# A change to a kernel

A Trainium2 kernel in raw Bass. Each change is traced through the code before it is run; then its result is given, and at the end why.

## The inputs

From the reference program:

~~~python
D_MODEL = 2048
BATCH = 1
SEQ = 256
DEPTH = 1
CHUNK = 64
HEAD_DIM = 128
N_MIX_HEADS = D_MODEL // HEAD_DIM
SB_HEADS = N_MIX_HEADS // 2
RET_HEADS = N_MIX_HEADS - SB_HEADS
SB_WIDTH = SB_HEADS * HEAD_DIM
RET_WIDTH = RET_HEADS * HEAD_DIM
MIX_WIDTH = SB_WIDTH + RET_WIDTH
IN_WIDTH = 3 * SB_WIDTH + 4 * RET_WIDTH
Q_BLOCK = 128
ROPE_THETA = 10000.0
PEER_HEADS = 8
PEER_KEYS = 128
PEER_EXPERTS = PEER_KEYS * PEER_KEYS
PEER_KEY_DIM = 256
PEER_HALF = PEER_KEY_DIM // 2
PEER_TOPK = 16
PEER_TOKEN_BLOCK = 128
LN_EPS = 1e-5
NORM_EPS = 1e-6
DEEPNORM_ALPHA = (2.0 * DEPTH) ** 0.25
DEEPNORM_BETA = (8.0 * DEPTH) ** -0.25
kernel_name = 'hybrid_sb_retention_peer_block'
_drawn_inputs = setup_inputs
def setup_inputs(seed: int = 0) -> dict:
    key = jax.random.key(seed)
    ks = jax.random.split(key, 14)
    f32 = jnp.float32
    def nrm(k, shape, scale):
        return scale * jax.random.normal(k, shape, f32)
    return {
        'x': jax.random.normal(ks[0], (BATCH, SEQ, D_MODEL), f32),
        'w_in': nrm(ks[1], (DEPTH, D_MODEL, IN_WIDTH), D_MODEL ** -0.5),
        'sb_norm_w': 1.0 + nrm(ks[2], (DEPTH, SB_WIDTH), 0.02),
        'ret_norm_w': 1.0 + nrm(ks[3], (DEPTH, RET_WIDTH), 0.02),
        'w_out': nrm(ks[4], (DEPTH, MIX_WIDTH, D_MODEL), DEEPNORM_BETA * MIX_WIDTH ** -0.5),
        'ln1_w': 1.0 + nrm(ks[5], (DEPTH, D_MODEL), 0.02),
        'ln1_b': nrm(ks[6], (DEPTH, D_MODEL), 0.02),
        'w_pq': nrm(ks[7], (DEPTH, D_MODEL, PEER_HEADS * PEER_KEY_DIM), D_MODEL ** -0.5),
        'sub_keys': nrm(ks[8], (DEPTH, PEER_HEADS, 2, PEER_KEYS, PEER_HALF), PEER_HALF ** -0.5),
        'expert_u': nrm(ks[9], (DEPTH, PEER_EXPERTS, D_MODEL), D_MODEL ** -0.5),
        'expert_v': nrm(ks[10], (DEPTH, PEER_EXPERTS, D_MODEL), DEEPNORM_BETA),
        'ln2_w': 1.0 + nrm(ks[11], (DEPTH, D_MODEL), 0.02),
        'ln2_b': nrm(ks[12], (DEPTH, D_MODEL), 0.02),
    }
def setup_inputs(seed=0):
    import zlib
    import numpy as np
    out = dict(_drawn_inputs(seed))
    spreads = {}
    factors = {'ret_norm_w': 3.145, 'ln2_w': 8.46, 'ln2_b': 8.457, 'sb_norm_w': 2.842}
    for name, (base, spread) in spreads.items():
        noise = np.random.default_rng([zlib.crc32(name.encode()), seed]).standard_normal(out[name].shape)
        drawn = base * np.exp(spread * noise) if base else spread * noise
        out[name] = __import__('jax').numpy.asarray(drawn.astype(out[name].dtype))
    for name, factor in factors.items():
        out[name] = (out[name] * factor).astype(out[name].dtype)
    return out
~~~

## The kernel

This version passes the check below. Parts that the changes do not touch are left out, as marked.

~~~python
from contextlib import ExitStack
import numpy as np
import concourse.bass as bass
from concourse import mybir
P = 128
SEQ, D = 256, 2048
TB = SEQ // P
KT = D // P
HD = 128
SBH, RTH = 8, 8
INW = 3 * SBH * HD + 4 * RTH * HD
CHUNK = 64
PH, PKEYS, TOPK = 8, 128, 16
SETS = 2 * PH
EXPERTS = PKEYS * PKEYS
NT = EXPERTS // P
COLS = 512
# ... lines 18 to 22 left out
G_IN, G_OUT, G_PQ = INW // COLS, D // COLS, D // COLS
Q_OUT = G_IN * KT
Q_PQ = Q_OUT + G_OUT * KT
Q_U = Q_PQ + G_PQ * KT
Q_V = Q_U + NT * 4
RAWS, SPLITS = 4, 4
PAIRS = NT // 2
PAIRS_A = 26
SOFT = TB * PH
PICKS = PAIRS_A
GATE0 = PICKS + 2
# ... lines 34 to 38 left out
LATE = 2 * PAIRS_A - 1
AT_MIX0, AT_MIX1 = 24, 11
HALF = KT // 2
HELD = 4
HELD_AT = NT - HELD
SHIFTS, RSTDS = 1, 3
# ... lines 45 to 50 stand in the diff
    ACT, ALU, AX = mybir.ActivationFunctionType, mybir.AluOpType, mybir.AxisListType
    ctx = ExitStack()
    with ctx:
        base = 16512
        def at(name, shape, dt, offset):
            return nc.alloc_sbuf_tensor_at(name, [P, *shape], dt, offset=offset)
# ... lines 57 to 60 left out
        act_hi = at("act_hi", [KT, SEQ], f32r, A_HI)
        act_lo = at("act_lo", [KT, SEQ], f32r, A_LO)
        raw = at("raw", [RAWS, 2, COLS], f32, RAW)
# ... lines 64 to 92 left out
        q_nat = at("q_nat", [TB, D], f32, W0 + 16384)
        q_t = at("q_t", [KT, SEQ], f32, W0 + 32768)
        u_cols = at("u_cols", [RAWS, 2, COLS], f32, W0 + 57344)
        keys_t = at("keys_t", [SETS, PKEYS], f32, W0 + 49152)
        keys_nat = at("keys_nat", [SETS, HD], f32, W0 + 90112)
        scores = at("scores", [TB, SETS, PKEYS], f32, W0 + 98304)
# ... lines 99 to 121 left out
        ps = ctx.enter_context(nc.psum_tensor("ps", [P, 8, COLS], f32))
        x1_dram = nc.dram_tensor("x1_dram", (P, TB, D), f32, kind="Internal").ap()
        ident, iota = small[:, 0, :], small[:, 1, :]
# ... lines 125 to 133 left out
        raw_ready = [sem(f"raw_ready{i}") for i in range(RAWS)]
        hi_ready = sem("hi_ready")
        lo_ready = sem("lo_ready")
        split_free = sem("split_free")
        acc_free = sem("acc_free")
        turned = sem("turned")
        turn_hi = sem("turn_hi")
        turn_done = sem("turn_done")
# ... lines 142 to 151 left out
        qk_turned, q_out = sem("qk_turned"), sem("q_out")
# ... lines 153 to 159 left out
        sc_ready, sc_out = sem("sc_ready"), sem("sc_out")
# ... lines 161 to 176 left out
        MEAN, VAR, RSTD, NHALF, SHIFT, BN = 0, 16, 48, 80, 112, 160
# ... lines 178 to 205 left out
        def _(sp):
            def dense(view, first_q, g, wait, col=None):
                for kk in range(KT // 2):
                    if wait or kk >= RAWS:
                        sp.wait_ge(lo_ready, g * KT + first_q + 2 * kk + 2 - 2 * RAWS)
                    sp.dma_start(raw[:, kk % RAWS, :, :],
                                 view[:, 2 * kk:2 * kk + 2, bass.ds(g * COLS if col is None else col, COLS)]
                                 ).then_inc(raw_ready[kk % RAWS], 16)
            def out_pair(pair):
                for n in range(4 * HALF // 2):
                    kind, g, k = n // HALF, n % HALF // (HALF // 2), n % (HALF // 2)
                    sp.wait_ge(lo_ready, Q_OUT + pair * 4 * HALF + 2 * n + 2 - 2 * RAWS)
                    sp.dma_start(raw[:, n % RAWS, :, :],
                                 w_out_v[:, kind * HALF + 2 * k:kind * HALF + 2 * k + 2,
                                         (2 * pair + g) * COLS:(2 * pair + g + 1) * COLS]
                                 ).then_inc(raw_ready[n % RAWS], 16)
            def by_rows(g, wait):
                for kk in range(KT // 2):
                    if wait or kk >= RAWS:
                        sp.wait_ge(lo_ready, g * KT + Q_PQ + 2 * kk + 2 - 2 * RAWS)
                    c = 2 * kk % 8
                    for r in range(ROWS):
                        sp.dma_start(raw[32 * r:32 * r + 32, kk % RAWS, :, :],
                                     w_pq_v[kk // 4, r, :, c:c + 2, bass.ds(g * COLS, COLS)]
                                     ).then_inc(raw_ready[kk % RAWS], 16)
# ... lines 231 to 235 left out
            def u_pair(i):
                for k in range(RAWS):
                    sp.wait_ge(dve_turned, turned_at(k, i - 1))
                    u_half(i, k)
# ... lines 240 to 269 left out
            for k in range(RAWS):
                sp.wait_ge(lo_ready, Q_U - 2 * RAWS + 2 * k + 2)
# ... lines 272 to 277 left out
            def v_pairs(first, end):
                with sp.Fori(first, end) as i:
                    for n in range(RAWS):
                        sp.wait_ge(lo_ready, i * 8 + (Q_V + 2 * n + 2 - 2 * RAWS))
# ... lines 282 to 296 left out
            for n in range(2 * HELD):
                sp.wait_ge(lo_ready, Q_V + HELD_AT * 4 + 2 * n + 2 - 2 * RAWS)
# ... lines 299 to 306 left out
        def _(pe):
            pe.sem_inc(split_free, SPLITS)
            def turn(fill, sources):
                if fill >= 4:
                    pe.wait_ge(turn_done, fill - 3)
                for i, s in enumerate(sources):
                    last = nc.tensor.transpose(ps[:, 4 + fill % 4, i * P:(i + 1) * P], s, ident)
                last.then_inc(turned, 1)
# ... lines 315 to 318 left out
            def dense(g, parity, after=None):
                pe.wait_ge(acc_free, g + 1)
                for k in range(KT):
                    pe.wait_ge(lo_ready, g * KT + (k + 1))
                    for b in range(TB):
                        c = slice(b * P, (b + 1) * P)
                        last = three(ps[:, 2 * parity + b, :], act_hi[:, k, c], act_lo[:, k, c],
                                     split_hi[:, k % SPLITS, :], split_lo[:, k % SPLITS, :], k == 0, k == KT - 1)
                    last.then_inc(split_free, 1)
                    if after:
                        after(k)
# ... lines 330 to 335 left out
            pe.wait_ge(turn_done, F_X + 8)
# ... lines 337 to 339 left out
            def sb_head(it):
                def after(k):
                    if k == AT_TURN:
                        pe.wait_ge(staged, it + 1)
                        pe.wait_ge(qk_out, it)
                        for n in range(4):
                            last = nc.tensor.transpose(ps[:, 4, n * P:(n + 1) * P], stage[:, n // 2, n % 2, :], ident)
                        last.then_inc(qk_turned, 1)
# ... lines 348 to 374 left out
            def rt_cols(it, kind):
                first = (3 * SBH + kind * RTH + it) * HD
                return slice(first, first + HD)
            def turn_qk(it):
                pe.wait_ge(qk_out, SBH)
                pe.wait_ge(q_out, it)
                for n in range(4):
                    last = nc.tensor.transpose(ps[:, 4, n * P:(n + 1) * P], proj[:, n % 2, rt_cols(it, n // 2)], ident)
                last.then_inc(qk_turned, 1)
            def z_product(it):
                p = it % 2
                pe.wait_ge(q_out, it + 1)
# ... lines 387 to 391 left out
            def values(it):
                p, v = it % 2, rt_cols(it, 2)
                pe.wait_ge(acc_free, G_IN)
# ... lines 395 to 400 left out
            def turn_mixed(kind, f):
                b, col = f // 2, (kind * HALF + f % 2 * 4) * P
                pe.wait_ge(sb_ready, (b + 1) * SBH) if kind == 0 else pe.wait_ge(mixed_ready, b + 1)
                turn(F_MIX + 4 * kind + f, [mixed[:, b, col + i * P:col + (i + 1) * P] for i in range(4)])
            def rt_heads(first):
                def after(k):
                    n, it = first + k, (first + k) // 2
                    if n % 2 == 0:
                        if 0 <= it - 2 < RTH:
                            values(it - 2)
                        if 0 <= it - 1 < RTH:
                            z_product(it - 1)
                        if it < RTH:
                            turn_qk(it)
                    if 0 <= n - AT_MIX0 < 4:
                        turn_mixed(0, n - AT_MIX0)
                return after
            for s in range(2):
                dense(RT_AT + s, s, rt_heads(s * KT))
            def out_half(pair, kind, after=None):
                for s in range(2):
                    if kind == 0:
                        pe.wait_ge(acc_free, G_IN + 2 * pair + s + 1)
                    for kk in range(HALF):
                        k, n = kind * HALF + kk, s * HALF + kk
                        pe.wait_ge(lo_ready, Q_OUT + (2 * pair + kind) * 2 * HALF + n + 1)
                        for b in range(TB):
                            c = slice(b * P, (b + 1) * P)
                            last = three(ps[:, 2 * s + b, :], act_hi[:, k, c], act_lo[:, k, c],
                                         split_hi[:, n % SPLITS, :], split_lo[:, n % SPLITS, :], k == 0, k == KT - 1)
                        last.then_inc(split_free, 1)
                        if after:
                            after(n)
# ... lines 434 to 436 left out
            pe.wait_ge(turn_done, F_MIX + 4)
            out_half(0, 0, second_mix)
            pe.wait_ge(turn_done, F_MIX + 8)
# ... lines 440 to 443 left out
            for f in range(4):
                for i in range(4):
                    last = nc.tensor.transpose(ps[:, 4 + f, i * P:(i + 1) * P], keys_nat[:, 4 * f + i, :], ident)
                last.then_inc(keys_turned, 1)
            pe.wait_ge(keys_out, 4)
            def turn_x1(f):
# ... lines 450 to 452 left out
                turn(F_X1 + f, [x1_cols[:, b, (k + i) * P:(k + i + 1) * P] for i in range(4)])
            def second_half(k):
                if k < 4:
                    turn_x1(4 + k)
                if k == HALF - 1:
                    pe.wait_ge(turn_done, F_X1 + 8)
            for f in range(4):
                turn_x1(f)
            pe.wait_ge(turn_done, F_X1 + 4)
# ... lines 462 to 482 stand in the diff
                        pe.wait_ge(score_free, pair * 2 + (q // 4 + 1))
                    pe.wait_ge(lo_ready, pair * 8 + (Q_U + q + 1))
                    for i in range(4):
                        last = three(ps[:, q // 4, 0:SEQ], split_hi[:, q % SPLITS, i * P:(i + 1) * P],
                                     split_lo[:, q % SPLITS, i * P:(i + 1) * P], act_hi[:, q % 4 * 4 + i, :],
                                     act_lo[:, q % 4 * 4 + i, :], q % 4 == 0 and i == 0, q % 4 == 3 and i == 3)
                    last.then_inc(split_free, 1)
                    if after:
                        after(q)
            def picks_after(q):
                if q == 5:
                    pe.wait_ge(topk_done, 1)
                    for a, bank, col in ((0, 2, 0), (1, 3, 0), (2, 2, SEQ)):
                        for b in range(TB):
                            last = nc.tensor.transpose(ps[:, bank, col + b * P:col + (b + 1) * P],
                                                       pick_n[:, a, b, :], ident)
                    last.then_inc(picks_turned, 1)
            def gates_after(n0):
                def after(q):
                    if q % 4 == 1:
                        n, parity = n0 + q // 4, q // 4
                        pe.wait_ge(weighted, n + 1)
                        pe.wait_ge(gates_free, n + 1)
                        for i in range(4):
                            last = nc.tensor.matmul(ps[:, 2 + parity, i * P:(i + 1) * P], hot[:, parity, 1, i, :],
# ... lines 508 to 514 stand in the diff
            with pe.Fori(GATE0, GATE0 + GATES // 2) as i:
                score_pair(i, gates_after(i * 2 - 2 * GATE0))
            with pe.Fori(GATE0 + GATES // 2, PAIRS - 1) as i:
                score_pair(i)
            score_pair(PAIRS - 1)
            def value_tile(n0, t, first, last_tile):
                pe.wait_ge(w_lo, (n0 // 4 + t + 1) if isinstance(n0, int) else n0 // 4 + (t + 1))
                for q in range(4 * t, 4 * t + 4):
                    if first and q < 2:
                        pe.wait_ge(score_free, NT + q + 1)
                    pe.wait_ge(lo_ready, n0 + (Q_V + q + 1))
                    for b in range(TB):
                        c = slice(b * P, (b + 1) * P)
                        last = three(ps[:, b * 4 + q % 4, :], whalf_hi[:, t, c], whalf_lo[:, t, c],
                                     split_hi[:, q % SPLITS, :], split_lo[:, q % SPLITS, :], first, last_tile)
                    last.then_inc(split_free, 1)
            def value_pair(n0, first):
                for t in range(2):
                    value_tile(n0, t, first and t == 0, False)
            pe.wait_ge(gates_free, GATES + 2)
            value_pair(0, True)
            with pe.Fori(1, HELD_AT // 2) as i:
# ... lines 537 to 542 left out
            for half in range(2):
                for t in range(HELD):
                    for q in (2 * half, 2 * half + 1):
                        pe.wait_ge(lo_ready, Q_V + HELD_AT * 4 + half * 2 * HELD + 2 * t + q % 2 + 1)
                        last = held_tile(0, t, q)
                        if t == HELD - 1:
                            last.then_inc(values_ready, 1)
            for q in range(4):
                for t in range(HELD):
                    last = held_tile(1, t, q)
                last.then_inc(values_ready, 1)
        @block.scalar
        def _(act):
            chain = Chain(act, a_chain)
            act.sem_inc(acc_free, 2)
            act.sem_inc(score_free, 2)
            def split(n, q, values=False, by_rows=False):
                if q % 2 == 0 and by_rows:
                    act.wait_ge(raw_ready[q // 2], PQ_RAW + (n - Q_PQ) // 8 * DMA4 + DMA4)
                elif q % 2 == 0:
                    start = (V_RAW - Q_V * DMA1 // 8) if values else 0
                    act.wait_ge(raw_ready[q // 2], n * (DMA1 // 8) + (start + DMA1))
                act.wait_ge(split_free, n + (q + 1))
                nc.scalar.activation(split_hi[:, q % SPLITS, :], raw[:, q // 2, q % 2, :], ACT.Copy
                                     ).then_inc(hi_ready, 1)
            def dense_group(g, parity, evacuate, after=None, by_rows=False):
                for q in range(4, 20):
                    n = g * KT + q // 8 * 8
# ... lines 571 to 575 left out
            def mixed_hi(kind, f):
                act.wait_ge(turned, F_MIX + 4 * kind + f + 1)
# ... lines 578 to 581 left out
            def turned_hi(first, begin=0, end=8):
                for f in range(first + begin, first + end):
                    act.wait_ge(turned, f + 1)
# ... lines 585 to 591 left out
            def to_proj(stride, first):
                def evacuate(g, parity):
                    act.wait_ge(split_free, g * KT + (KT + SPLITS))
                    nc.scalar.activation(proj[:, :, bass.ds(g * (stride * COLS) + first * COLS, COLS)],
                                         ps[:, 2 * parity:2 * parity + 2, :], ACT.Copy).then_inc(acc_free, 1)
# ... lines 597 to 600 left out
            def sb_head(it):
                def after(q):
                    if q == AT_TURN + 4:
                        act.wait_ge(qk_turned, it + 1)
                        act.wait_ge(z_ready, it)
                        nc.scalar.activation(qk_t[:, 0, :, :].rearrange("p a t -> p (a t)"), ps[:, 4, :], ACT.Copy
                                             ).then_inc(qk_out, 1)
                    if q == AT_Z + 4:
                        act.wait_ge(z_ready, it + 1)
                        act.wait_ge(spm_ready, it)
                        nc.scalar.activation(soft_l[:, :], ps[:, 5, 0:384], ACT.Abs).then_inc(soft_abs, 1)
                    if q == AT_Z + 5:
                        act.wait_ge(soft_abs, it + 1)
                        nc.scalar.activation(soft_l[:, :], soft_l[:, :], ACT.Exp, scale=-1.0).then_inc(soft_exp, 1)
                    if q == AT_Z + 6:
                        act.wait_ge(soft_exp, it + 1)
                        nc.scalar.activation(soft_l[:, :], soft_l[:, :], ACT.Ln, bias=1.0).then_inc(soft_ready, 1)
                    if q == AT_SUMS + 5:
                        act.wait_ge(la_ready, it + 1)
                        act.wait_ge(o_ready, it)
                        nc.scalar.activation(soft_a[:, 0, :], soft_p[:, :], ACT.Exp).then_inc(a_ready, 1)
                    if q == AT_VALUES + 4:
                        act.wait_ge(o_ready, it + 1)
                        nc.scalar.activation(mixed[:, :, bass.ds(it * HD, HD)],
                                             ps[:, 7, 0:256].rearrange("p (b d) -> p b d", b=TB), ACT.Copy
                                             ).then_inc(o_out, 1)
                return after
            nc.scalar.preload_act_table_set("natural_log_exp_and_others")
            with act.Fori(SB_AT // 2, SB_AT) as i:
                for s in range(2):
                    dense_group(i * 2 + s, s, to_proj(2, -7), sb_head(i * 2 + (s - SB_AT)))
            with act.Fori(SB_AT, RT_AT // 2) as i:
                for s in range(2):
                    dense_group(i * 2 + s, s, to_proj(1, 0), sb_head(i * 2 + (s - SB_AT)))
            def qk_to_sbuf(it):
                act.wait_ge(qk_turned, SBH + it + 1)
                act.wait_ge(z_ready, max(SBH, SBH + it - 1))
                nc.scalar.activation(qk_t[:, it % 2, :, :].rearrange("p a t -> p (a t)"), ps[:, 4, :], ACT.Copy
                                     ).then_inc(q_out, 1)
            def result_out(it):
                act.wait_ge(o_ready, SBH + it + 1)
                nc.scalar.activation(mixed[:, :, (SBH + it) * HD:(SBH + it + 1) * HD],
                                     ps[:, 7, 0:256].rearrange("p (b d) -> p b d", b=TB), ACT.Copy
                                     ).then_inc(o_out, 1)
            def rt_heads(first):
                def after(q):
                    n, it = first + q - 4, (first + q - 4) // 2
                    if n % 2 == 0:
                        if 0 <= it - 2 < RTH:
                            result_out(it - 2)
                        if it < RTH:
                            qk_to_sbuf(it)
                    if 0 <= n - AT_MIX0 < 4:
                        mixed_hi(0, n - AT_MIX0)
                return after
            for s in range(2):
                dense_group(RT_AT + s, s, to_proj(1, 0), rt_heads(s * KT))
            gate_cols = slice(INW - RTH * HD, INW)
            for n in range(4, 20):
                split(Q_OUT + n // 8 * 8, n % 8)
                if n == 4:
                    act.wait_ge(acc_free, G_IN + 2)
# ... lines 663 to 667 left out
            for n in range(20, G_OUT * KT + 4):
                split(Q_OUT + n // 8 * 8, n % 8, by_rows=n >= G_OUT * KT)
            for f in range(4):
                act.wait_ge(keys_turned, f + 1)
                nc.scalar.activation(keys_t[:, 4 * f:4 * f + 4, :].rearrange("p s k -> p (s k)"), ps[:, 4 + f, :],
                                     ACT.Copy).then_inc(keys_out, 1)
            def scale_last(n, buf):
                act.wait_ge(shift_ready, n + 1)
                part = x_piece(buf, 3)
                nc.scalar.activation(part, part, ACT.Identity, scale=stats[:, RSTD + TB - 1:RSTD + TB],
                                     bias=stats[:, SHIFT:SHIFT + 1]).then_inc(last_scaled, 1)
            scale_last(0, x_nat)
            turned_hi(F_X1, 0, 4)
# ... lines 681 to 686 stand in the diff
                nc.scalar.activation(q_nat[:, :, n * COLS:(n + 1) * COLS], ps[:, 2 * parity:2 * parity + 2, :],
# ... lines 688 to 697 stand in the diff
                src = u_cols[:, q // 2, q % 2, :] if part_a else ps[:, 4 + q % 4, :]
                nc.scalar.activation(split_hi[:, q % SPLITS, :], src, ACT.Copy).then_inc(hi_ready, 1)
            def gelu(pair, t, is_late):
                act.wait_ge(split_free, pair * 8 + (Q_U + SPLITS + 4 * t + 4))
                if is_late:
# ... lines 703 to 713 left out
            sc3 = scores[:, :, :, :].rearrange("p b s k -> p (b s) k")
            def stage_set(n, s):
                if not isinstance(n, int):
                    act.wait_ge(ranked, n - 1)
                nc.scalar.activation(head_s[:, s, :, :], sc3[:, bass.ds(n * 2, 2), :], ACT.Copy
                                     ).then_inc(set_staged, 1)
            def keep_set(n, s):
                act.wait_ge(ranked, n + 1)
                nc.scalar.activation(idx_f[:, bass.ds(n, 1), :, :].rearrange("p a c k -> p (a c) k"), head_i[:, s, :, :],
                                     ACT.Copy)
# ... lines 724 to 732 stand in the diff
                if staged_set is not None:
                    stage_set(*staged_set)
                split_u(pair + 1, 0, next_a)
                if groups is not None:
                    hot_rows(groups, 0)
                for q in range(1, 4):
                    split_u(pair + 1, q, next_a)
                gelu(pair, 1, 1 in late_tiles)
                if groups is not None:
                    hot_rows(groups + 1, 1)
# ... lines 743 to 760 stand in the diff
            u_pair(SOFT - 1, True, True, kept=(SOFT - 2, 0))
            u_pair(SOFT, True, True, kept=(SOFT - 1, 1))
            with act.Fori(SOFT + 1, PAIRS_A - 6) as i:
                u_pair(i, True, True)
            act.wait_ge(best_ready, 1)
            nc.scalar.activation(best[:, :, :], best[:, :, :], ACT.Exp).then_inc(exp_ready, 1)
            nc.scalar.preload_act_table_set("gelu_and_others")
            with act.Fori(PAIRS_A - 6, PAIRS_A - 1) as i:
                u_pair(i, True, True)
            u_pair(PAIRS_A - 1, True, False, (1,))
            u_pair(PICKS, False, False, (0, 1))
            with act.Fori(GATE0 - 1, GATE0 - 1 + GATES // 2) as i:
                u_pair(i, False, False, (0, 1), i * 2 - (2 * GATE0 - 2))
            with act.Fori(GATE0 - 1 + GATES // 2, PAIRS - 1) as i:
                u_pair(i, False, False, (0, 1))
            for q in range(4, 8):
                split_u(PAIRS - 1, q, False)
            def split_w(n, t, static=False):
                act.wait_ge(split_free, n + (Q_V + SPLITS + 4 * t - 4) if static or t > 0 else n + (Q_V + SPLITS - 4))
                nc.scalar.activation(whalf_hi[:, t % 2, :],
                                     wexp[:, bass.ds(n // 4 + t, 1), :].rearrange("p a t -> p (a t)"), ACT.Copy
# ... lines 782 to 785 left out
            for q in range(3):
                split(Q_V, q, True)
            gelu(PAIRS - 1, 1, True)
            split(Q_V, 3, True)
            act.wait_ge(late_used, NT - LATE + 2)
            with act.Fori(0, HELD_AT // 2 - 1) as i:
                split_w(i * 8, 1)
                for q in range(4, 8):
                    split(i * 8 + Q_V, q, True)
                split_w(i * 8, 2)
                for q in range(4):
                    split(i * 8 + (Q_V + 8), q, True)
            n = HELD_AT * 4 - 8
            split_w(n, 1)
            for q in range(4, 8):
                split(n + Q_V, q, True)
            for t in range(HELD):
                nc.scalar.activation(wend_hi[:, t, :], wexp[:, HELD_AT + t, :], ACT.Copy).then_inc(w_hi, 1)
            for half in range(2):
                for t in range(HELD):
                    act.wait_ge(raw_ready[t], V_RAW + (HELD_AT // 2 + half + 1) * DMA1)
                    for q in range(2):
                        nc.scalar.activation(end_hi[:, t, 2 * half + q, :], raw[:, t, q, :], ACT.Copy).then_inc(hi_ready, 1)
# ... lines 809 to 818 left out
        def _(dve):
            chain = Chain(dve, v_chain)
            vec = nc.vector
            def split(n, q):
                dve.wait_ge(hi_ready, n + (q + 1))
                vec.tensor_tensor(split_lo[:, q % SPLITS, :], raw[:, q // 2, q % 2, :],
                                  split_hi[:, q % SPLITS, :].bitcast(f32), ALU.subtract).then_inc(lo_ready, 1)
# ... lines 826 to 830 left out
            def turned_lo(first, order, begin=0, end=8):
                for f in range(first + begin, first + end):
                    dve.wait_ge(turn_hi, order * 8 + f - first + 1)
                    fb, k = fill_place(f - first)
                    vec.tensor_tensor(act_lo[:, k:k + 4, fb * P:(fb + 1) * P],
                                      ps[:, 4 + f % 4, :].rearrange("p (k t) -> p k t", k=4),
                                      act_hi[:, k:k + 4, fb * P:(fb + 1) * P].bitcast(f32), ALU.subtract
                                      ).then_inc(turn_done, 1)
# ... lines 839 to 843 left out
            def sb_head(it):
                def after(q):
                    if q == AT_Z + 4:
                        dve.wait_ge(soft_abs, it + 1)
                        vec.tensor_tensor(z_sb[:, :], ps[:, 5, 0:384], masked, ALU.subtract).then_inc(z_masked, 1)
                    if q == AT_Z + 7:
                        dve.wait_ge(soft_ready, it + 1)
                        dve.wait_ge(a_ready, it)
                        dve.wait_ge(z_masked, it + 1)
                        vec.scalar_tensor_tensor(out=soft_p[:, :], in0=z_sb[:, :], scalar=0.0, in1=soft_l[:, :],
                                                 op0=ALU.max, op1=ALU.add).then_inc(soft_max, 1)
                        dve.wait_ge(soft_max, it + 1)
                        vec.tensor_tensor(soft_p[:, :], soft_p[:, :], causal, ALU.mult).then_inc(spm_ready, 1)
                    if q == AT_SUMS + 4:
                        dve.wait_ge(c_ready, it + 1)
                        vec.tensor_tensor(soft_p[:, :], z_sb[:, :], ps[:, 6, 0:384], ALU.subtract).then_inc(la_ready, 1)
                    if q == AT_VALUES + 6:
                        dve.wait_ge(o_out, it + 1)
                        for b in range(TB):
                            vec.bn_stats(bn_sb[:, b, bass.ds(it * 6, 6)], mixed[:, b, bass.ds(it * HD, HD)]
                                         ).then_inc(sb_bn_ready, 1)
# ... lines 865 to 926 left out
            def mixed_lo(kind, f):
# ... lines 928 to 930 left out
                vec.tensor_tensor(act_lo[:, k:k + 4, f // 2 * P:(f // 2 + 1) * P],
                                  ps[:, 4 + f, :].rearrange("p (k t) -> p k t", k=4), part.bitcast(f32),
                                  ALU.subtract).then_inc(turn_done, 1)
            def rt_heads(first):
                def after(q):
                    n, it = first + q - 4, (first + q - 4) // 2
                    if n == 0:
                        sb_variances()
                    if n % 2 == 0 and 0 <= it - 1 < RTH:
                        decayed(it - 1)
                    if n % 2 == 1 and 1 <= it <= SBH:
                        for m in (2 * it - 2, 2 * it - 1):
                            sb_norm(m // SBH, m % SBH)
                    if n % 2 == 0 and 0 <= it - 3 < RTH:
                        head_stats(it - 3)
                    if n == AT_MIX0 - 2:
                        head_variances()
                    if 0 <= n - AT_MIX0 < 4:
                        mixed_lo(0, n - AT_MIX0)
                    if n >= AT_MIX0 + 4:
                        norm_step(n - AT_MIX0 - 4)
# ... lines 952 to 963 left out
            def residual(g):
                dve.wait_ge(split_free, Q_OUT + g // 2 * 4 * HALF + (3 + g % 2) * HALF + SPLITS)
                s, part = g % 2, x_nat[:, :, g * COLS:(g + 1) * COLS]
                vec.scalar_tensor_tensor(out=part, in0=part, scalar=ALPHA, in1=ps[:, 2 * s:2 * s + 2, :],
                                         op0=ALU.mult, op1=ALU.add).then_inc(acc_free, 1)
                dve.wait_ge(acc_free, G_IN + g + 3)
# ... lines 970 to 972 left out
            for n in range(20, G_OUT * KT + 4):
                split(Q_OUT + n // 8 * 8, n % 8)
# ... lines 975 to 978 left out
            def row_stats(n):
# ... lines 980 to 985 left out
                last = MEAN + 2 * (TB - 1)
                vec.scalar_tensor_tensor(out=stats[:, SHIFT:SHIFT + 1], in0=stats[:, last:last + 1], scalar=-1.0,
                                         in1=stats[:, RSTD + TB - 1:RSTD + TB], op0=ALU.mult, op1=ALU.mult
                                         ).then_inc(shift_ready, 1)
            def norm_piece(n):
# ... lines 991 to 994 left out
                for r in range(ROWS):
                    some = slice(256 * r, 256 * r + 256)
                    last = vec.scalar_tensor_tensor(out=strided(x_piece(x1_cols, n))[:, r, :, :],
# ... lines 998 to 1001 left out
                return last
            dve.wait_ge(bn_ready, G_OUT * TB)
# ... lines 1004 to 1008 left out
            norm_piece(2).then_inc(x1_ready, 1)
            def second_half(q):
                if q < 8:
                    turned_lo(F_X1, 2, q, q + 1)
            dense_group(G_IN + G_OUT, second_half)
# ... lines 1014 to 1025 stand in the diff
                                  split_hi[:, q % SPLITS, :].bitcast(f32), ALU.subtract).then_inc(lo_ready, 1)
            def turn_u(pair, k, part_a=False):
                dve.wait_ge(raw_ready[k], pair * DMA4 + (U_RAW + DMA4))
                if part_a:
                    if not (isinstance(pair, int) and pair == 0):
                        dve.wait_ge(lo_ready, pair * 8 + (Q_U + 2 * k - 6))
                    dst = u_cols[:, k, :, :]
                else:
                    if not (isinstance(pair, int) and pair == PAIRS_A and k < 2):
                        dve.wait_ge(lo_ready, pair * 8 + (Q_U + 2 * k - 2))
                    dst = ps[:, 4 + k % 2 * 2:6 + k % 2 * 2, :]
                vec.transpose(dst.rearrange("p a (c g i) -> p g (a c) i", g=4, i=32),
                              raw[:, k, :, :].rearrange("p a (b c q) -> p (a b) c q", b=2, c=8)
                              ).then_inc(dve_turned, 1)
            def split_turn(pair, k, turns=True):
                split_u(pair, 2 * k)
                split_u(pair, 2 * k + 1)
                if turns:
                    turn_u(pair + 1, k - 2)
            class LoopChain:
                def __init__(self, i, first, steps):
                    self.i, self.first, self.steps, self.n = i, first, steps, 0
                def add(self, instruction):
                    self.n += 1
                    instruction.then_inc(v_chain, 1)
                    return self.n
                def until(self, n):
                    dve.wait_ge(v_chain, self.i * self.steps + (self.first + n))
                    dve.sem_inc(carried, 1)
# ... lines 1055 to 1062 stand in the diff
                cols = [head_s[:, s, c, :] for c in range(2)]
                half_rest = [rest[:, c * PKEYS:(c + 1) * PKEYS] for c in range(2)]
                pairs = flat(cand[:, :, :])
                dve.wait_ge(set_staged, n + 1)
                dve.sem_inc(carried, 1)
                dve.wait_ge(set_kept, n + 1)
                dve.sem_inc(carried, 1)
                turn_u(n + 1, 0, True)
# ... lines 1071 to 1080 left out
                turn_u(n + 1, 1, True)
# ... lines 1082 to 1087 left out
                first = lc.add(vec.max(head_b[:, s, 0:8], pairs))
                turn_u(n + 1, 2, True)
                lc.until(first)
# ... lines 1091 to 1094 left out
                turn_u(n + 1, 3, True)
                lc.until(second)
                vec.max_index(head_p[:, s, 8:16], head_b[:, s, 8:16], rest[:, :]).then_inc(ranked, 1)
            with dve.Fori(0, PH) as i:
# ... lines 1099 to 1113 left out
            def u_pair(pair, groups=None, between=None):
                for k in (2, 3):
                    split_turn(pair, k)
                    if k == 2:
                        if groups is not None:
                            dve.wait_ge(gates_free, groups + 2)
                        late_tile(pair, -1)
                if groups is not None:
                    apply_gates(groups, 0)
                for k in (4, 5):
                    split_turn(pair, k)
                    if k == 4:
                        if groups is not None:
                            dve.wait_ge(gates_free, groups + 3)
                        late_tile(pair, 0)
                if groups is not None:
                    apply_gates(groups + 1, 1)
                if between:
                    between()
# ... lines 1133 to 1185 left out
            dve.wait_ge(lo_ready, Q_U + 8 * PAIRS_A)
# ... lines 1187 to 1233 left out
            for half in range(2):
                for t in range(HELD):
                    for q in range(2):
                        dve.wait_ge(hi_ready, Q_V + HELD_AT * 4 + half * 2 * HELD + 2 * t + q + 1)
                        vec.tensor_tensor(end_lo[:, t, 2 * half + q, :], raw[:, t, q, :],
                                          end_hi[:, t, 2 * half + q, :].bitcast(f32), ALU.subtract).then_inc(lo_ready, 1)
# ... lines 1240 to 1279 left out
        def _(pool):
# ... lines 1281 to 1292 left out
            def in_tile(g, k):
                pool.wait_ge(lo_ready, g * KT + k)
# ... lines 1295 to 1312 left out
            pool.wait_ge(acc_free, 4)
            with pool.Fori(0, 5) as i:
                stage_head(i)
            pool.wait_ge(tab_in, 16 * TABLE_PIECES)
            pool.wait_ge(acc_free, q_at + 2)
# ... lines 1318 to 1321 left out
            pool.wait_ge(acc_free, k_at + 2)
# ... lines 1323 to 1338 left out
            for n in range(5):
                pool.wait_ge(var_ready, n + 1)
                first, w = ((0, 16), (0, 16), (0, TB), (0, 1), (1, 1))[n]
                eng.tensor_tensor(stats[:, RSTD + first:RSTD + first + w], stats[:, VAR + first:VAR + first + w],
# ... lines 1343 to 1347 left out
                        cols = slice(INW - RTH * HD, INW)
                        eng.tensor_tensor(proj[:, b, cols], proj[:, b, cols], norm_w[:, SBH * HD:D], ALU.mult
                                          ).then_inc(gate_weighted, 1)
                if n == 2:
                    norm_last()
                    def split_lo_u(pair, q):
# ... lines 1354 to 1359 stand in the diff
                    pool.wait_ge(sc_ready, 8)
                    free_rows, kept_rows = 56, 88
                    eng.memset(wexp[:, LATE:free_rows, :], 1.0).then_inc(ones_ready, 1)
                    with pool.Fori(1, PAIRS_A) as i:
                        for q in range(8):
                            split_lo_u(i, q)
                    pool.wait_ge(lo_ready, Q_U + 8 * PAIRS_A)
# ... lines 1367 to 1384 left out
                    with pool.Fori(0, GATES // 2 - 1) as i:
# ... lines 1386 to 1429 left out
~~~

## The check

Each version is built for the chip and then run in the instruction-level simulator with its race detector on. The run must end, and the outputs must be finite and agree with the reference within bounds. A version can fail by a data race, a semaphore race, a deadlock, NaN or inf, wrong values, a read of memory that it has not written, or a refusal by the build. The simulator fills memory that was never written with NaN and refuses most reads of bytes that still belong to an earlier tile. The race detector takes semaphore waits and drains, with what follows from them, as order. Queue order serves between TensorE's matmuls and transposes, except in the row-tile case below; on another engine it does not order a compute instruction's write after an earlier compute instruction's read, whatever the distance. It also counts as data races, when nothing orders them, two engines on one PSUM bank and 32-partition quadrant, reads included; two matmuls from different row tiles of one tiling mode into one bank and quadrant; and two Pool instructions in which different Q7 cores both read or both write the same 16 partitions, the cores being counted from each operand's start partition. A wait on an engine's compute instruction covers its earlier compute instructions. Most reads of SBUF or PSUM bytes last written under another tensor's name are refused, padding included.

## Change 1, to the kernel above

~~~diff
--- before.py
+++ after.py
@@ -45,6 +45,8 @@
 ROWS = 4
 DMA1, DMA4 = 16, 16 * ROWS
 F_X, F_MIX, F_X1, F_Q = 0, 8, 16, 24
+EARLY = 6
+AT_Q, AT_SCORE = 2, 5
 def layer_kernel(nc, x, w_in, sb_norm_w, ret_norm_w, w_out, ln1_w, ln1_b, w_pq, sub_keys,
                  expert_u, expert_v, ln2_w, ln2_b, tables, small_tables, out):
     f32, f32r, u32 = mybir.dt.float32, mybir.dt.float32r, mybir.dt.uint32
@@ -462,21 +464,37 @@
             first = G_IN + G_OUT
             dense(first, 0, second_half)
             dense(first + 1, 1)
-            with pe.Fori(1, G_PQ // 2) as i:
-                for s in range(2):
-                    dense(i * 2 + (first + s), s)
-            pe.wait_ge(acc_free, G_IN + G_OUT + G_PQ + 2)
-            for f in range(8):
-                turn(F_Q + f, [q_nat[:, f // 4, (f % 4 * 4 + i) * P:(f % 4 * 4 + i + 1) * P] for i in range(4)])
-            pe.wait_ge(turn_done, F_Q + 8)
-            for f in range(8):
-                if f >= 2:
-                    pe.wait_ge(sc_out, f - 1)
+            dense(first + 2, 0)
+            def turn_q(j):
+                b, n = j % 2, j // 2
+                pe.wait_ge(acc_free, G_IN + G_OUT + n + 3)
+                if j >= 2:
+                    pe.wait_ge(turn_done, F_Q + j - 1)
                 for i in range(4):
-                    s, b = f % 4 * 4 + i, f // 4
-                    last = nc.tensor.matmul(ps[:, 2 + f % 2, i * P:(i + 1) * P], q_t[:, s, b * P:(b + 1) * P],
-                                            keys_t[:, s, :], start=True, stop=True)
+                    col = (n * 4 + i) * P
+                    last = nc.tensor.transpose(ps[:, 4 + b, i * P:(i + 1) * P], q_nat[:, b, col:col + P], ident)
+                last.then_inc(turned, 1)
+            def score(j):
+                b, n = j % 2, j // 2
+                pe.wait_ge(turn_done, F_Q + j + 1)
+                if j >= 2:
+                    pe.wait_ge(sc_out, j - 1)
+                for i in range(4):
+                    last = nc.tensor.matmul(ps[:, 6 + b, i * P:(i + 1) * P], q_t[:, n * 4 + i, b * P:(b + 1) * P],
+                                            keys_t[:, n * 4 + i, :], start=True, stop=True)
                 last.then_inc(sc_ready, 1)
+            def last_group(k):
+                if 0 <= k - AT_Q < EARLY:
+                    turn_q(k - AT_Q)
+                if 0 <= k - AT_SCORE < EARLY:
+                    score(k - AT_SCORE)
+            dense(first + 3, 1, last_group)
+            def rest_of_scores(q):
+                for j in range(EARLY, 8):
+                    if q == 0:
+                        turn_q(j)
+                    if q == 3:
+                        score(j)
             def score_pair(pair, after=None):
                 for q in range(8):
                     if q % 4 == 0:
@@ -508,7 +526,8 @@
                                                     hot[:, parity, 0, i, :], start=True, stop=True)
                         last.then_inc(gate_ready, 1)
                 return after
-            with pe.Fori(0, PICKS) as i:
+            score_pair(0, rest_of_scores)
+            with pe.Fori(1, PICKS) as i:
                 score_pair(i)
             score_pair(PICKS, picks_after)
             score_pair(PICKS + 1)
@@ -681,6 +700,7 @@
             def second_half(q):
                 if q < 8:
                     turned_hi(F_X1, q, q + 1)
+            nc.scalar.preload_act_table_set("gelu_and_others")
             def to_q(g, parity):
                 n = g - G_IN - G_OUT
                 act.wait_ge(split_free, g * KT + KT + SPLITS)
@@ -688,10 +708,6 @@
                                      ACT.Copy).then_inc(acc_free, 1)
             for g in range(G_IN + G_OUT, G_IN + G_OUT + G_PQ - 1):
                 dense_group(g, g % 2, to_q, second_half if g == G_IN + G_OUT else None, True)
-            g = G_IN + G_OUT + G_PQ - 1
-            for q in range(4, 16):
-                split(g * KT + q // 8 * 8, q % 8, by_rows=True)
-            to_q(g, g % 2)
             def split_u(pair, q, part_a):
                 act.wait_ge(dve_turned, turned_at(q // 2, pair))
                 act.wait_ge(split_free, pair * 8 + (Q_U + q + 1))
@@ -724,9 +740,11 @@
                 nc.scalar.activation(best[:, bass.ds(n, 1), :].rearrange("p a k -> p (a k)"), head_b[:, s, :], ACT.Copy)
                 nc.scalar.activation(pos_u[:, bass.ds(n, 1), :].rearrange("p a k -> p (a k)"), head_p[:, s, :],
                                      ACT.Copy).then_inc(set_kept, 1)
-            def u_pair(pair, part_a, next_a, late_tiles=(), groups=None, kept=None, staged_set=None):
+            def u_pair(pair, part_a, next_a, late_tiles=(), groups=None, kept=None, staged_set=None, after=None):
                 for q in range(4, 8):
                     split_u(pair, q, part_a)
+                    if after is not None:
+                        after(q)
                 gelu(pair, 0, 0 in late_tiles)
                 if kept is not None:
                     keep_set(*kept)
@@ -743,18 +761,34 @@
             act.wait_ge(x1_out, 16)
             act.sem_inc(late_used, 2)
             act.sem_inc(set_kept, 2)
-            for f in range(8):
-                act.wait_ge(sc_ready, f + 1)
-                nc.scalar.activation(scores[:, f // 4, f % 4 * 4:f % 4 * 4 + 4, :].rearrange("p s k -> p (s k)"),
-                                     ps[:, 2 + f % 2, :], ACT.Copy).then_inc(sc_out, 1)
-                if f == 1:
+            def score_out(j):
+                b, n = j % 2, j // 2
+                act.wait_ge(sc_ready, j + 1)
+                nc.scalar.activation(scores[:, b, n * 4:n * 4 + 4, :].rearrange("p s k -> p (s k)"), ps[:, 6 + b, :],
+                                     ACT.Copy).then_inc(sc_out, 1)
+            g = G_IN + G_OUT + G_PQ - 1
+            for q in range(4, 16):
+                split(g * KT + q // 8 * 8, q % 8, by_rows=True)
+                if 0 <= q - 5 - AT_SCORE < EARLY:
+                    score_out(q - 5 - AT_SCORE)
+                if q == AT_SCORE + 7:
                     act.wait_ge(sc_out, 1)
-                    for s in range(2):
-                        stage_set(s, s)
-                if f >= 4:
-                    split_u(0, f - 4, True)
-            nc.scalar.preload_act_table_set("gelu_and_others")
-            u_pair(0, True, True)
+                    for n in range(2):
+                        stage_set(n, n)
+            for q in range(3):
+                split_u(0, q, True)
+            to_q(g, g % 2)
+            split_u(0, 3, True)
+            def rest_of_scores(q):
+                for j in range(EARLY, 8):
+                    if q == 4:
+                        act.wait_ge(turned, F_Q + j + 1)
+                        nc.scalar.activation(q_t[:, 12:16, j % 2 * P:(j % 2 + 1) * P],
+                                             ps[:, 4 + j % 2, :].rearrange("p (k t) -> p k t", k=4), ACT.Copy
+                                             ).then_inc(turn_done, 1)
+                    if q == 7:
+                        score_out(j)
+            u_pair(0, True, True, after=rest_of_scores)
             with act.Fori(0, PH - 1) as i:
                 u_pair(i * 2 + 1, True, True, kept=(i * 2, 0), staged_set=(i * 2 + 2, 0))
                 u_pair(i * 2 + 2, True, True, kept=(i * 2 + 1, 1), staged_set=(i * 2 + 3, 1))
@@ -1014,12 +1048,6 @@
             with dve.Fori(1, G_PQ - 1) as i:
                 dense_group(i + (G_IN + G_OUT))
             g = G_IN + G_OUT + G_PQ - 1
-            for q in range(4, 16):
-                split(g * KT + q // 8 * 8, q % 8)
-            for f in range(8):
-                dve.wait_ge(turned, F_Q + f + 1)
-                vec.tensor_copy(q_t[:, f % 4 * 4:f % 4 * 4 + 4, f // 4 * P:(f // 4 + 1) * P],
-                                ps[:, 4 + f % 4, :].rearrange("p (k t) -> p k t", k=4)).then_inc(turn_done, 1)
             def split_u(pair, q):
                 dve.wait_ge(hi_ready, pair * 8 + (Q_U + q + 1))
                 vec.tensor_tensor(split_lo[:, q % SPLITS, :], ps[:, 4 + q % 4, :],
@@ -1055,8 +1083,18 @@
             def flat(ap, pattern="p a b -> p (a b)"):
                 return ap.rearrange(pattern)
             TOP_STEPS = 30
-            dve.wait_ge(turn_done, F_Q + 8)
-            for k in range(RAWS):
+            def q_out(j):
+                b, n = j % 2, j // 2
+                dve.wait_ge(turned, F_Q + j + 1)
+                vec.tensor_copy(q_t[:, n * 4:n * 4 + 4, b * P:(b + 1) * P],
+                                ps[:, 4 + b, :].rearrange("p (k t) -> p k t", k=4)).then_inc(turn_done, 1)
+            for q in range(4, 16):
+                split(g * KT + q // 8 * 8, q % 8)
+                if 0 <= q - 5 - AT_Q < EARLY:
+                    q_out(q - 5 - AT_Q)
+                if q in (13, 15):
+                    turn_u(0, (q - 13) // 2, True)
+            for k in (2, 3):
                 turn_u(0, k, True)
             c0 = chain.n
             def rank_set(lc, n, s):
@@ -1354,6 +1392,7 @@
                         pool.wait_ge(hi_ready, pair * 8 + (Q_U + q + 1))
                         eng.tensor_tensor(split_lo[:, q % SPLITS, :], u_cols[:, q // 2, q % 2, :],
                                           split_hi[:, q % SPLITS, :].bitcast(f32), ALU.subtract).then_inc(lo_ready, 1)
+                    pool.wait_ge(lo_ready, Q_U)
                     for q in range(8):
                         split_lo_u(0, q)
                     pool.wait_ge(x1_out, 16)
~~~

### Trace

1. Hunks in order.
 - Constants `EARLY = 6`, `AT_Q, AT_SCORE = 2, 5`.
 - PE: the last two query groups are unrolled. `turn_q` uses banks 4 and 5, `score` uses banks 6 and 7. Six of each run inside the last group; jobs 6 and 7 run inside `score_pair(0)`.
 - ACT: the gelu table preload moves earlier. The last group's splits move below `act.wait_ge(x1_out, 16)`. `score_out` and two `stage_set` calls are interleaved, `to_q` comes after three `split_u`, and `u_pair` gains `after`.
 - DVE: `q_out(j)` and two `turn_u(0, k)` move into the last group, and the wait `turn_done, F_Q + 8` goes.
 - Pool: `pool.wait_ge(lo_ready, Q_U)` is added.

2. Counts. `Q_U` = (G_IN+8)·KT, and the last group is g = G_IN+7, so g·KT+16 = Q_U. `acc_free` starts at 2, so evacuating group g brings it to g+3. `turn_q` waits `G_IN + G_OUT + n + 3`, which is the evacuation of group first+n. It therefore reads q_nat columns n·512 onward only after `to_q` wrote them. For n = 3 the value is first+6, as in the removed wait `G_PQ + 2`.

3. PSUM banks. The last group accumulates in banks 2 and 3, the new work uses 4 to 7, and group first+2 uses 0 and 1.
 - Bank 4 was last used by the F_X1 turns. PE waited `turn_done, F_X1 + 8` in `second_half`, and each of those DVE counts follows `turn_hi`, so ACT's reads are covered too.
 - Reuse of 4+b: `turn_q(j)` waits F_Q+j-1, which is `q_out(j-2)`. Reuse of 6+b: `score(j)` waits `sc_out` j-1, which is `score_out(j-2)`.
 - Does `score_pair(0)` hit bank 0 while `to_q(first+2)` still reads it? Its `score_free` wait is met by the initial 2. However, `turn_q(4)` at k = 6 already waited for that evacuation, and PE waits hold for what follows.

4. Does the last group deadlock? ACT split q needs k = q-4 finished.
 - First: k = 2 issues `turn_q(0)`, and DVE copies it after split 7. `score(0)` at k = 5 needs that copy. Split 7 needs only k = 3.
 - Middle: k = 7 issues `turn_q(5)`, which needs F_Q+4, `q_out(3)` after DVE split 10. ACT split 10 needs the increment of k = 6, already issued. `score(2)` needs `score_out(0)` after ACT split 10, which holds as well.
 - Last: `score(5)` at k = 10 needs `q_out(5)` (DVE q = 12, needing ACT split 12 and k = 8) and `sc_out` 4, `score_out(3)` after ACT split 13, needing k = 9. `score_out(5)` at q = 15 then completes. No cycle.

5. U turns. SP loads u slot 0 after `lo_ready` Q_U-6 and slot 1 after Q_U-4. DVE reaches `turn_u(0,0)` after 14 splits of the group (Q_U-2) and `turn_u(0,1)` at Q_U. Slots 2 and 3 need Q_U-2 and Q_U, both met. ACT `split_u(0,0..2)` needs `split_free` Q_U+1..Q_U+3, which is k = 12, 13, 14. `to_q` needs k = 15, whose split 15 DVE does before the turn at that q. The order of `dve_turned` increments stays k = 0, 1, 2, 3.

6. Does `lo_ready` race? Pool could see hi Q_U+1 while DVE still owes lo Q_U-2 to Q_U, because ACT now splits u before the group ends. The added `pool.wait_ge(lo_ready, Q_U)` puts every Pool increment after all of DVE's. Overwriting split_lo slot 0 follows hi Q_U+1, which follows PE's k = 12.

7. `turn_done` now has increments from two engines. ACT's seventh follows `turned` F_Q+7, sent by `turn_q(6)`. PE issues that after `score(5)` waited F_Q+6, so all DVE increments precede. `turn_q(7)` waits F_Q+6, which covers bank 5. This closes.

8. Pair 0. ACT `split_u(0,4)` needs PE q = 0, whose split_free increment precedes `after(0)`. ACT's rest at q = 4 waits for `turn_q(6)` and `turn_q(7)`, which need `to_q`, already issued by ACT. `score(6)` at PE q = 3 waits F_Q+7 and `sc_out` 5, and `score(7)` waits F_Q+8 and 6. ACT `score_out(6)` comes after split 7, needing `split_free` Q_U+8, the increment of PE q = 3 before its `after`. `score(7)` does not need `score_out(6)`. No cycle.

9. Same-engine read after write on `scores`. `stage_set(0)` and `stage_set(1)` read rows 0 to 3, written by j = 0, with `sc_out` 1 waited. `stage_set(2)` reads rows 4 and 5, written by j = 2 at q = 12. Its wait `ranked` 1 leads back to `set_staged` 1. At q = 12 `score_out(2)` is issued before `stage_set(0)`, so it is covered. `stage_set(4)` reads j = 4 (q = 14), and `ranked` 3 leads back to `stage_set(2)`, later still. `stage_set(6)` reads j = 6 from pair 0, earlier than `stage_set(4)`. All close.

10. Space and names. q_t ends at W0+49152, keys_t at 57344, u_cols at 73728; keys_nat starts at 90112 and scores at 98304. These do not overlap. Pool's wexp memset still waits `sc_ready` 8, now `score(7)`. Where head_s and the ranking scratch lie is left out, so whether they share q_nat, alive longer now, cannot be settled.

11. The new DVE name `q_out` hides the semaphore inside that block only. The printed DVE lines use no such semaphore; ACT and PE keep the outer one.

12. `act.wait_ge(x1_out, 16)` now stands before the last group's splits. The issue of that DMA is left out. If it were queued behind the last group's weight loads, there would be a cycle; no printed line shows that. The early gelu table must serve Copy: the Trainium skill's ScalarE activation page says copy appears in every set.

13. The riskiest new access is Pool's early write and count on split_lo, closed by `pool.wait_ge(lo_ready, Q_U)`. The early reuse of bank 0 is closed by `turn_q(4)`'s `acc_free` wait. Remaining doubt sits in unprinted placements. The forecast is a pass.

Verdict before the run: it passes the check (chance of passing: 75 in 100).

### Result

The version passed the check. It also gave the right result on a Trainium2 chip.

## Why change 1 passed

A near version failed with a semaphore race:

~~~text
SemaphoreRace: Pool (I-8225) increments semaphore 105:lo_ready from 352 to 353 and is not ordered after PE (I-3267)'s wait for it >= 351, which can be met by DVE (I-7325) (incremented it to 351) and also by this update: on hardware the wait may pass after either.
~~~

From that version to this one:

~~~diff
--- before.py
+++ after.py
@@ -1393,4 +1393,5 @@
                         eng.tensor_tensor(split_lo[:, q % SPLITS, :], u_cols[:, q // 2, q % 2, :],
                                           split_hi[:, q % SPLITS, :].bitcast(f32), ALU.subtract).then_inc(lo_ready, 1)
+                    pool.wait_ge(lo_ready, Q_U)
                     for q in range(8):
                         split_lo_u(0, q)
~~~

The place most easily broken is the hand-over of `lo_ready` from DVE to Pool at `Q_U` = 22·16 = 352.

ACT now issues `for q in range(3): split_u(0, q, True)` before the last group ends. `split_u(0, 0, True)` needs `split_free` 353, which is PE's k = 12, and the slot 0 turn. DVE makes that turn after its fourteenth split of the group, at `lo_ready` 350. With only its `hi_ready` wait of 353, Pool's first `split_lo_u` could therefore add its count while DVE still owed 351 and 352.

The near version's message shows this: PE's wait for 351 is k = 14 (336 + 15), and Pool's increment, 352 to 353 in that run, is not ordered after it. PE could then pass k = 14 on Pool's count, before `split_lo` slot 2 held its data. No run shows that wrong read.

`pool.wait_ge(lo_ready, Q_U)`, the one line that differs, holds Pool until DVE's counts up to 352 are in, so Pool can no longer meet that wait. The rule is that an increment which a wait did not count, but which could also meet it in place of one that it counted, must be ordered after that wait or after the increments that the wait counted.

Before the change, ACT's `act.wait_ge(sc_ready, f + 1)` ahead of `split_u(0, f - 4, True)` put Pool behind PE's whole last group.

The trace in hindsight. Step 6 decided it, and its cause is the real one. Two of its phrases are false. "DVE still owes lo Q_U-2 to Q_U": `split_u(0, 0, True)` waits for the turn after fourteen splits, so 350 is already in and only 351 and 352 are owed. "puts every Pool increment after all of DVE's": DVE raises `lo_ready` again later, in its `split_u` and value splits; the line orders Pool after DVE's counts up to 352.

Steps 10 and 12 rested on left-out lines: the place of `head_s` and the issue of the `x1_out` DMA. The passing run reported no overlap fault and no deadlock there; the simulator run alone would settle nothing about the chip, where the right result is a separate fact.

To carry over. When work is moved earlier so that a second engine begins to count on a semaphore another engine still raises, check that its first increment is ordered after the first engine's last count before the hand-over, or after the waits that those counts meet, not merely after its own input.
